# Gated MLP and sparse attention block for prompt and paged decode

A Trainium2 kernel in Tile, and a series of changes to it. Each change is traced through the code, then its result is given.

The kernel projects 64 sample tokens and 1024 prompt tokens with split high and low weights, runs a gated MLP branch and an attention branch, and ends in an output projection with a norm. TensorE accumulates in PSUM, ScalarE and VectorE evacuate and normalise, and SyncE issues the plain loads and stores. For the cached past of the eight sample sequences, `page_table` is broadcast to all partitions and turned into the gather tables `idx` and `idx3` with the help of the small constant `c_gather`, held in `onb`. In the middle phase the generators `sample_compress` and `prompt_attention` are interleaved by work counters under `tc.manual_schedule`, which fixes the order of PE, Activation and DVE. Tiles come from tagged pools, and the framework adds the semaphores that order each reader after its writer.

## The inputs

The reference program's inputs, by name, type and shape:

~~~text
x_prompt: float32 [1, 1024, 1024]
x_sample: float32 [8, 8, 1024]
cache_kv: float32 [1, 640, 128, 4, 2, 64]
state_win: float32 [1, 8, 512, 2, 2, 64]
page_table: int32 [8, 64]
norm_g: float32 [1, 1024]
w_in: float32 [1, 1024, 3352]
ln_g: float32 [1, 512]
ln_b: float32 [1, 512]
w_s: float32 [1, 8, 128, 128]
b_s: float32 [1, 8, 128]
cmp_pos: float32 [1, 2, 32, 64]
w_cmp1: float32 [1, 2, 2048, 128]
b_cmp1: float32 [1, 2, 128]
w_cmp2: float32 [1, 2, 128, 64]
w_out: float32 [1, 1024, 1024]
final_g: float32 [1024]
~~~

## The kernel

This version passes the check below. Parts that the changes do not touch are left out, as marked.

~~~python
from contextlib import ExitStack
import numpy as np
import concourse.bass as bass
import concourse.tile as tile
from concourse import mybir
from concourse.masks import make_identity
from concourse._compat import with_exitstack
F32 = mybir.dt.float32
F32R = mybir.dt.float32r
BF16 = mybir.dt.bfloat16
I32 = mybir.dt.int32
AF = mybir.ActivationFunctionType
ALU = mybir.AluOpType
AX = mybir.AxisListType
PSUM = bass.MemoryType.PSUM
DRAM = bass.MemoryType.DRAM
P = 128
SEQ = 1024
NS = 64
NB = 8
TD = 8
T = NS + SEQ
NT = 9
DM = 1024
KC = DM // P
DA = 512
HD = 64
PAST = 8192
EPS = 1e-6
NEG = -1e30
SCALE = 0.125
C_U, C_V, C_ZA, C_Q, C_KV, C_G, C_ZB = 0, 512, 1024, 1536, 2048, 2816, 2840
D_IN = 3352
TGRP = [(0, 364), (364, 362), (726, 362)]
def tok_cols(t):
    return (0, NS) if t == 0 else (NS + P * (t - 1), P)
# ... lines 37 to 44 left out
):
    nc = tc.nc
    V, A, G, TE, SY = nc.vector, nc.scalar, nc.gpsimd, nc.tensor, nc.sync
    def pool(es, name, bufs=1, space=None, side=None):
        kw = {} if space is None else {"space": space}
        if side is not None:
            kw["side"] = side
        if space is not DRAM:
            kw["reuse_waits"] = "tile"
        return es.enter_context(tc.tile_pool(name=name, bufs=bufs, **kw))
# ... lines 55 to 59 left out
    q_scr = dram.tile([2, P, 4, T], F32, name="q_scr")
    b_scr = dram.tile([P, 4, T], F32, name="b_scr")
    kcv_scr = dram.tile([SEQ, 256], F32, name="kcv_scr")
    k_scr = dram.tile([SEQ, 256], F32, name="k_scr")
    a_scr = dram.tile([P, 4, T], F32, name="a_scr")
    g_scr = dram.tile([NS, 24], F32, name="g_scr")
    cp = pool(ctx, "cp")
    ident = cp.tile([P, P], F32, name="ident")
    make_identity(nc, ident)
    identb = cp.tile([P, P], BF16, name="identb")
    V.tensor_copy(identb, ident)
    pers = pool(ctx, "pers")
    vn = pers.tile([P, NT, 256], F32, name="vn")
    gates = pers.tile([P, NT, 24], F32, name="gates")
    V.memset(gates[:, 0, :], 0.0)
    qsT = pers.tile([P, 2, 4, NS], F32, name="qsT")
    idx = pers.tile([P, 4, P], I32, name="idx")
    pgt = pers.tile([NB, 64], I32, name="pgt")
    idx3 = pers.tile([P, 64, 3], I32, name="idx3")
    gs = pers.tile([P, 4, 3], F32, name="gs")
    ks_nat = pers.tile([NS, 256], F32, name="ks_nat")
    with ExitStack() as es:
# ... lines 82 to 89 left out
        xh0 = pxT.tile([P, KC, NS + T], F32R, name="xh")
        xh = xh0[:, :, NS:]
        xl = pxT.tile([P, KC, T], F32R, name="xl")
        def rstd_of(ms):
            a, b, c = (ptmp.tile([P, NT], F32, name=f"rs{i}", tag=f"rs{i}", bufs=4)[:, :ms.shape[1]] for i in range(3))
            V.tensor_scalar(a, ms, EPS, None, op0=ALU.add)
            V.reciprocal(b, a)
            A.activation(c, b, AF.Sqrt)
            return newton(a, b, c)
        def newton(a, b, c):
            V.tensor_tensor(b, c, c, op=ALU.mult)
            V.tensor_tensor(b, b, a, op=ALU.mult)
            V.tensor_scalar(b, b, -0.5, 1.5, op0=ALU.mult, op1=ALU.add)
            V.tensor_tensor(c, c, b, op=ALU.mult)
            return c
        def load_w(c0, n, perm=None):
            wh, wl, splits = load_raw(c0, n, perm)
            for split in splits:
                split()
            return wh, wl
        def load_raw(c0, n, perm=None, low=(V, V)):
# ... lines 111 to 113 left out
            wh = pw.tile([P, KC, 280], F32R, name="wh", tag="wh")
            wl = pw.tile([P, KC, 280], F32R, name="wl", tag="wl")
            for half in range(2):
                raw = praw.tile([P, 4, 280], F32, name="wraw", tag="wraw")
# ... lines 118 to 124 left out
                def split(copy=A.copy, half=half, raw=raw):
                    ks = slice(half * 4, half * 4 + 4)
                    copy(wh[:, ks, :n], raw[:, :, :n])
                    low[half].tensor_tensor(wl[:, ks, :n], raw[:, :, :n], wh[:, ks, :n].bitcast(F32), op=ALU.subtract)
                splits.append(split)
            return wh, wl, splits
        def proj_tok(w, n, evac, tiles=(1, 2, 3, 4, 5, 6, 7, 8, 0)):
            wh, wl = w
            for t in tiles:
                c0, m = tok_cols(t)
                acc = psA.tile([P, 512], F32, name="acc", tag="acc")
                if t == 0:
                    for k in range(KC):
                        for ww in (wh, wl):
                            TE.matmul(acc[:, :n], xh0[:, k, 0:P], ww[:, k, :n], start=(k == 0 and ww is wh),
                                      stop=(k == KC - 1 and ww is wl))
                    both_ = ptmp.tile([NS, 280], F32, name="hilo", tag="hilo", bufs=1)
                    A.copy(both_[:, :n], acc[NS:, :n])
                    V.tensor_tensor(both_[:, :n], both_[:, :n], acc[:NS, :n], op=ALU.add)
                    evac(t, m, both_)
                    continue
                for i in range(3 * KC):
                    k, c = (i % KC, i // KC) if t == 1 else (i // 3, i % 3)
                    xx, ww = ((xh, wh), (xl, wh), (xh, wl))[c]
                    TE.matmul(acc[:, :n], xx[:, k, c0:c0 + P], ww[:, k, :n], start=(i == 0), stop=(i == 3 * KC - 1))
                evac(t, m, acc)
        with ExitStack() as es2:
            px = pool(es2, "px", 2)
            gB = px.tile([P, DM], F32, name="gB", bufs=1)
            table = ptmp.tile([P, 1], F32, name="table", bufs=1)
# ... lines 155 to 157 left out
            ss = px.tile([P, NT], F32, name="ss", bufs=1)
            V.memset(ss, 1.0)
            ss2 = px.tile([P, 1], F32, name="ss2", bufs=1)
            X = {}
            def load_x(t):
                n = tok_cols(t)[1]
                xt = px.tile([P, DM], F32, name="xt", tag="xt", bufs=4)
# ... lines 165 to 169 left out
            def square(t):
                n, (xt, cuts) = tok_cols(t)[1], X[t]
                sq = px.tile([P, DM], BF16, name="sq", tag="sq", bufs=1)
                for i, cs in enumerate(cuts):
                    A.activation(sq[:n, cs], xt[:n, cs], AF.Square, scale=1.0 / 32,
                                 accum_out=ss2 if i else ss[:n, t:t + 1])
            def root_a(t):
                rs = [ptmp.tile([P, NT], F32, name=f"rs{i}", tag=f"rs{i}", bufs=4)[:, :1] for i in range(3)]
                V.tensor_scalar(rs[0], ss[:, t:t + 1], EPS, ss2 if t == 1 else None, op0=ALU.add,
                                **({"op1": ALU.add} if t == 1 else {}))
                V.reciprocal(rs[1], rs[0])
                X[t] += (rs,)
            def root_b(t):
                rs = X[t][2]
                A.activation(rs[2], rs[1], AF.Sqrt)
            def norm(t):
                n, (xt, cuts, rs) = tok_cols(t)[1], X[t]
                r = newton(*rs)
                xn = px.tile([P, DM], F32, name="xn", tag="xn", bufs=3)
# ... lines 189 to 191 left out
            def x_T(t):
                (c0, n), xn = tok_cols(t), X.pop(t)
                for k4 in range(2):
                    pt = psT.tile([P, 4, P], F32, name="pt", tag="pt")
# ... lines 196 to 204 left out
            def ev_kcv(t, m, acc):
                s = ptmp.tile([P, 256], F32, name="kcv", tag="kcv")
# ... lines 207 to 256 left out
            with tc.high_priority(-3000):
                onb = px.tile([P, 9], F32, name="onb", bufs=1)
                SY.dma_start(onb[:, 8:9], c_gather[:, 8:9])
                for q in range(4):
                    for m in range(4):
                        r0 = 32 * q + 8 * m
                        SY.dma_start(onb[r0:r0 + 8, 0:8],
                                     c_gather[32 * q:32 * q + 32, 0:8].rearrange("(n m) k -> m n k", m=4)[m])
                ptb = px.tile([P, P, 4], I32, name="ptb", tag="sq", bufs=1)
                SY.dma_start(ptb.rearrange("p a b -> p (a b)"),
                             page_table.rearrange("(o b) n -> o (b n)", o=1).to_broadcast([P, NB * 64]))
                ptf = px.tile([P, P, 4], F32, name="ptf", bufs=1)
                V.tensor_copy(ptf, ptb)
                pg = px.tile([P, P], F32, name="pg", bufs=1)
                V.tensor_scalar(pg, ptf[:, :, 0], onb[:, 0:1], None, op0=ALU.mult)
                for i in range(1, 4):
                    V.scalar_tensor_tensor(pg, ptf[:, :, i], onb[:, i:i + 1], pg, op0=ALU.mult, op1=ALU.add)
                for m, c in ((0, 3), (1, 6), (2, 7)):
                    V.tensor_scalar(idx3[:, :, m].rearrange("p (a e) -> p a e", e=16),
                                    ptf.rearrange("p (a b e) i -> p a b e i", b=2, e=16)[:, :, c // 4, :, c % 4],
                                    256.0, onb[:, 8:9], op0=ALU.mult, op1=ALU.add)
                for j in range(4):
                    V.tensor_scalar(idx[:, j, :], pg, 256.0, onb[:, 4 + j:5 + j], op0=ALU.mult, op1=ALU.add)
        late = pool(es, "late")
        aT = pk1.tile([P, 4, T], F32, name="aT")
        cosB = late.tile([P, NT, 64], F32, name="cosB")
        sinB = late.tile([P, NT, 64], F32, name="sinB")
# ... lines 284 to 287 left out
        lngB = late.tile([P, 512], F32, name="lngB")
        lnbB = late.tile([P, 512], F32, name="lnbB")
        SY.dma_start(lngB, ln_g[0:1, :].to_broadcast([P, 512]))
        SY.dma_start(lnbB, ln_b[0:1, :].to_broadcast([P, 512]))
        tril = late.tile([P, P], F32, name="tril")
        SY.dma_start(tril, c_tril)
        blk = late.tile([NS, NS], F32, name="blk")
        SY.dma_start(blk, c_blk)
        bsB = late.tile([P, 4, P], F32, name="bsB")
# ... lines 297 to 299 left out
        v_sb = pool(es3, "pv").tile([P, NT, 512], F32, name="v_sb")
        def proj_col(w, nblk, evac):
            wh, wl = w
            for cb in range(nblk):
                for t0, n in TGRP:
                    acc = psA.tile([P, 512], F32, name="acc", tag="acc")
# ... lines 306 to 312 left out
        def ev_v(half):
            def f(t, m, acc):
                A.activation(v_sb[:m, t, half * 256:half * 256 + 256], acc[:m, :256], AF.Gelu_apprx_tanh)
            return f
        def ln_mix(t):
# ... lines 318 to 324 left out
            pm = psT.tile([P, 4, P], F32, name="pm", tag="pt")
# ... lines 326 to 336 left out
        def rope(dst, src, t, n, nh):
# ... lines 338 to 340 left out
            r1 = ptmp.tile([P, 4, 64], F32, name="r1", tag="r1")[:n, :nh]
            r2 = ptmp.tile([P, 4, 64], F32, name="r2", tag="r2")[:n, :nh]
# ... lines 343 to 346 left out
        def ev_kv(br):
            def f(t, m, acc):
                s = ptmp.tile([P, 128], F32, name="kraw", tag="kraw")
                o = ptmp.tile([P, 256], F32, name="krot", tag="krot")
                A.copy(s[:m], acc[:m, 0:128])
                A.copy(vn[:m, t, br * 128:br * 128 + 128], acc[:m, 128:256])
                kd = ks_nat[:, br * 128:br * 128 + 128] if t == 0 else o[:m, 0:128]
                rope(kd.rearrange("p (h d) -> p h d", d=64), s[:m].rearrange("p (h d) -> p h d", d=64), t, m, 2)
                V_ = vn[:m, t, br * 128:br * 128 + 128]
                if t == 0:
                    if br == 0:
                        SY.dma_start(kvs[:, 256:384], kd)
                        SY.dma_start(kvs[:, 384:512], V_)
                    else:
                        for b in range(NB):
                            SY.dma_start(wins[b, 504:512, 0:128], ks_nat[b * TD:(b + 1) * TD, 128:256])
                            SY.dma_start(wins[b, 504:512, 128:256], vn[b * TD:(b + 1) * TD, 0, 128:256])
                else:
                    r0 = (t - 1) * P
                    SY.dma_start(k_scr[r0:r0 + P, br * 128:br * 128 + 128], kd)
                    if br == 0:
                        SY.dma_start(kvp[r0:r0 + P, 256:384], kd)
                        SY.dma_start(kvp[r0:r0 + P, 384:512], V_)
                    elif r0 >= 512:
                        SY.dma_start(winp[r0 - 512:r0 - 512 + P, 0:128], kd)
                        SY.dma_start(winp[r0 - 512:r0 - 512 + P, 128:256], V_)
                if br == 1:
                    A.copy(gates[:m, t, :], acc[:m, 256:280])
# ... lines 375 to 377 left out
        wsT = late.tile([P, 8, P], F32, name="wsT")
        wsn = ptmp.tile([P, 8, P], F32, name="wsn", tag="wsn", bufs=1)
        SY.dma_start(wsn, w_s[0].rearrange("g t s -> t g s"))
        for g4 in range(2):
            pt = psT.tile([P, 4, P], F32, name="pt", tag="pt")
# ... lines 383 to 385 left out
        rep = late.tile([TD, NS], F32, name="rep")
        V.tensor_copy(rep.rearrange("s (b j) -> s b j", j=TD), ident[:TD, None, :TD].to_broadcast([TD, NB, TD]))
        pr = psT.tile([P, 512], F32, name="pr", tag="pt")
        w88 = late.tile([TD, 8, TD], F32, name="w88")
        V.tensor_copy(w88, wsT[:TD, :, :TD])
        TE.matmul(pr[:NS, :64], rep, w88.rearrange("s g t -> s (g t)"), start=True, stop=True)
        wbd = late.tile([NS, 8, NS], F32, name="wbd")
# ... lines 393 to 402 left out
        mv = late.tile([P, NT, 2], F32, name="mv")
        G.memset(mv, 1.0)
        ln_r = {}
        for g_ in ((1, 2, 3, 4, 5, 6, 7, 8), (0,)):
            for t in g_:
                n = tok_cols(t)[1]
                st = ptmp.tile([P, 6], F32, name="st", tag="st")
# ... lines 410 to 425 left out
        def ev_u(i, fn):
            def f(cb, t0, n, acc):
                s = puz.tile([P, 364], F32, name="uz", tag="uz", bufs=3)
                A.activation(s[:, :n], acc[:, :n], fn)
                a = aT[:, 2 * i + cb, t0:t0 + n]
                G.tensor_tensor(a, a, s[:, :n], op=ALU.mult)
            return f
# ... lines 433 to 437 left out
        cosT = pqT.tile([P, T], F32, name="cosT", bufs=1)
        sinT = pqT.tile([P, T], F32, name="sinT", bufs=1)
        SY.dma_start(cosT, c_cosT)
        SY.dma_start(sinT, c_sinT)
        def ev_q(i):
            def f(cb, t0, n, acc):
                g = 2 * i + cb
                q = pqT.tile([P, 364], F32, name="qT", tag="qT")[:, :n]
                sw = pqT.tile([P, 364], F32, name="qsw", tag="qsw")[:, :n]
                r = pqT.tile([P, 364], F32, name="qrT", tag="qrT")[:, :n]
                A.mul(q, acc[:, :n], SCALE)
                for k in range(4):
                    k2 = k ^ 1
                    A.mul(sw[32 * k:32 * k + 32], acc[32 * k2:32 * k2 + 32, :n], SCALE)
                G.tensor_tensor(r, q, cosT[:, t0:t0 + n], op=ALU.mult)
                G.tensor_tensor(sw, sw, sinT[:, t0:t0 + n], op=ALU.mult)
                G.tensor_tensor(r, r, sw, op=ALU.add)
                for j, x in ((0, q), (1, r)):
                    SY.dma_start(q_scr[j, :, g, t0:t0 + n], x)
                    if t0 == 0:
                        V.tensor_copy(qsT[:, j, g, :], x[:, 0:NS])
# ... lines 459 to 468 left out
        def ev_zb(i):
            def f(cb, t0, n, acc):
                s = puz.tile([P, 364], F32, name="uz", tag="uz", bufs=3)
                A.activation(s[:, :n], acc[:, :n], AF.Silu)
                SY.dma_start(b_scr[:, 2 * i + cb, t0:t0 + n], s[:, :n])
            return f
# ... lines 475 to 478 left out
    ocmp = pers2.tile([P, 4, 64], F32, name="ocmp")
    qb = pers2.tile([P, 2, NB, 64], F32, name="qb")
# ... lines 481 to 485 left out
    knT = pers2.tile([P, 2, NS], F32, name="knT")
    part_w = pers2.tile([P, 4, 2, 64], F32, name="part_w")
    st_w = pers2.tile([P, 4, 3, 2], F32, name="st_w")
    zlast = pers2.tile([P, 4, P], F32, name="zlast")
    def keys_T(kv_t, kt):
        pk = psP.tile([P, 4, P], F32, name="pk3", tag="p")
        for i in range(4):
            TE.transpose(pk[:, i, :], kv_t[:, i, 0:P], ident)
        A.copy(kt, pk.rearrange("p a t -> p (a t)"))
        return kt
    def probs_T(Pt, n, pT, copy=None):
        m = Pt.shape[1] // n
        pp_ = psP.tile([P, 4, P], F32, name="pp3", tag="p")
        for i in range(m):
            TE.transpose(pp_[:n, i, :], Pt[:, i * n:i * n + n], ident)
        (copy or V.tensor_copy)(pT[:n, :m], pp_[:n, :m])
        return [pT[:n, i, :] for i in range(m)]
    def weighted(o, pTs, vals, first, last):
        for i, pT in enumerate(pTs):
            for r in range(4):
                TE.matmul(o[r * 32:r * 32 + 32, :], pT[:, r * 32:r * 32 + 32],
                          vals[r // 2][i][:, (r % 2) * 64:(r % 2) * 64 + 64],
                          start=(first and i == 0), stop=(last and i == len(pTs) - 1), tile_position=(0, r * 32))
    with ExitStack() as es:
        pu = pool(es, "pu", 4)
        pt2 = pool(es, "pt2", 2)
        pat = pool(es, "pat", 2)
        c2 = pool(es, "c2")
        pr = pool(es, "pr", 4)
# ... lines 515 to 518 left out
        causb = c2.tile([P, 2, P], BF16, name="causb")
        cmask = c2.tile([P, 8, 64], F32, name="cmask")
        def load_masks():
            causf = pt2.tile([P, 2, P], F32, name="causf", tag="pc", bufs=1)
            SY.dma_start(causf, c_caus.rearrange("i q k -> q i k"))
            V.tensor_copy(causb, causf)
            SY.dma_start(cmask, c_cmask.rearrange("(t q) m -> q t m", q=P))
        imp = c2.tile([P, 512], F32, name="imp")
        sumg = c2.tile([P, 32], F32, name="sumg")
        expm = c2.tile([P, P], F32, name="expm")
# ... lines 529 to 531 left out
        pet = c2a.tile([P, 32], F32, name="pet")
        SY.dma_start(pet, cmp_pos[0].rearrange("k s (b d) -> (k s b) d", d=32))
        b1 = c2a.tile([P, 2], F32, name="b1")
        SY.dma_start(b1, b_cmp1[0].rearrange("k x -> x k"))
        pp = psP.tile([P, 512], F32, name="pp", tag="p")
        TE.transpose(pp[:32, :P], pet, ident)
        pe = c2a.tile([P, 4, 8], F32, name="pe")
        for q in range(4):
            V.tensor_copy(pe[32 * q:32 * q + 32], pp[:32, :P].rearrange("p (kr q c) -> p kr q c", q=4, c=8)[:, :, q, :])
        w2 = c2a.tile([P, 2, 64], F32, name="w2")
        SY.dma_start(w2, w_cmp2[0].rearrange("k x d -> x k d"))
        pU = c2a.tile([P, 2, 4, 4, 67], F32, name="pU", tag="kT")
# ... lines 544 to 549 left out
        for j2 in range(2):
            R = c2r.tile([P, 2, 2, 256], F32, name="Rp", tag="w1raw")
# ... lines 552 to 560 left out
        w1 = c2w.tile([P, 4, 8, P], F32, name="w1")
        pacc = psP.tile([P, 2, 2, 66], F32, name="pacc", tag="p")
# ... lines 563 to 572 left out
        bias1 = c2a.tile([P, 2], F32, name="bias1")
        V.tensor_tensor(bias1, pacc[:, :, 0, 65], b1, op=ALU.add)
        Gp = c2r.tile([P, 2, 2, 64], F32, name="Gp", tag="w1raw")
        for k in range(2):
            A.activation(Gp[:, k], pacc[:, k, :, 0:64], AF.Gelu_apprx_tanh, bias=bias1[:, k:k + 1])
        kcP = c2a.tile([P, P], F32, name="kcP")
        vcP = c2a.tile([P, P], F32, name="vcP")
        V.memset(kcP, 0.0)
        V.memset(vcP, 0.0)
        pm = psP.tile([P, 512], F32, name="pm", tag="p")
# ... lines 583 to 588 left out
        kT = c2a.tile([P, 4, SEQ], F32R, name="kT", tag="kT")
        for kt in range(8):
            if kt % 2 == 0:
                kd = c2r.tile([P, 8, 2, 64], F32, name="kd", tag="w1raw")
# ... lines 593 to 596 left out
            pk = psP.tile([P, 4, P], F32, name="pk2", tag="p")
# ... lines 598 to 603 left out
        newm = pat.tile([P, 4, NS], F32, name="newm", bufs=1)
        wmask = c2.tile([P, TD], F32, name="wmask")
        def sample_loads():
            SY.dma_start(sumg, c_sumg)
            SY.dma_start(expm, c_exp)
            SY.dma_start(newm, c_new.rearrange("r (p k) -> r p k", p=4))
            SY.dma_start(wmask, c_win)
        def sample_setup():
            pk0 = psP.tile([P, 4, P], F32, name="pk0", tag="p")
# ... lines 613 to 620 left out
        def window(p_):
            st = st_w[:, p_]
            kvw = pt2.tile([P, 2, 4, 256], F32, name="kvw", tag="G", bufs=1)
            kvt, kts = [kvw[:, b2] for b2 in range(2)], []
            for b2 in range(2):
                b = 2 * p_ + b2
                src = state_win[0, b].rearrange("t c h d -> t (c h d)")
                SY.dma_start(kvt[b2], src.rearrange("(i p) e -> p i e", p=P))
                SY.dma_start(wins[b, 0:120, :], kvt[b2][8:, 0, :])
                SY.dma_start(wins[b, 120:504, :].rearrange("(i p) e -> p i e", p=P), kvt[b2][:, 1:4, :])
            yield 0.0
            yield 0.0
            yield 0.0
            for b2 in range(2):
                kts.append(keys_T(kvt[b2], pat.tile([P, 512], F32, name="ktw", tag="WT", bufs=2)))
                yield 0.5
            pn = psP.tile([P, 512], F32, name="psn", tag="p")
            for br in range(2):
                for b2 in range(2):
                    TE.matmul(pn[b2 * 64:b2 * 64 + 64, br * NS:br * NS + NS], qb[:, 1, 2 * p_ + b2, :], knT[:, br, :],
                              start=True, stop=True)
            ps = psP.tile([P, 512], F32, name="psw", tag="p")
            for b2 in range(2):
                TE.matmul(ps[b2 * 64:b2 * 64 + 64, :], qb[:, 1, 2 * p_ + b2, :], kts[b2], start=True, stop=True)
            Sw = pat.tile([P, 512], F32, name="Sw", bufs=1)
            Sn = pat.tile([P, P], F32, name="Sn", bufs=1)
            V.tensor_tensor(Sn[:, 0:NS], pn[:, 0:NS], newm[:, p_, :], op=ALU.add)
            V.tensor_tensor(Sn[:, NS:P], pn[:, NS:P], newm[:, p_, :], op=ALU.add)
            V.reduce_max(st[:, 0], Sn.rearrange("p (a k) -> p a k", k=NS), axis=AX.X)
            V.tensor_tensor(Sw[:, 0:TD], ps[:, 0:TD], wmask, op=ALU.add)
            A.copy(Sw[:, TD:512], ps[:, TD:512])
            yield 1.2
            V.reduce_max(st[:, 1, 1:2], Sw, axis=AX.X)
            V.tensor_tensor(st[:, 0, 1:2], st[:, 0, 1:2], st[:, 1, 1:2], op=ALU.max)
            V.tensor_scalar(st[:, 2], st[:, 0], -1.0, None, op0=ALU.mult)
            s2 = pt2.tile([P, 1], F32, name="s2", tag="s2")
            A.activation(Sw, Sw, AF.Exp, bias=st[:, 2, 1:2], accum_out=s2)
            for k in range(2):
                A.activation(Sn[:, k * NS:k * NS + NS], Sn[:, k * NS:k * NS + NS], AF.Exp, bias=st[:, 2, k:k + 1],
                             accum_out=st[:, 1, k:k + 1])
            yield 0.0
            V.tensor_tensor(st[:, 1, 1:2], st[:, 1, 1:2], s2, op=ALU.add)
            pw_ = probs_T(Sw, P, pat.tile([P, 4, P], F32, name="pTw", tag="WT", bufs=2))
            pn_ = probs_T(Sn, NS, pat.tile([P, 4, P], F32, name="pTn", tag="WT", bufs=2))
            yield 0.6
            o = psP.tile([P, 512], F32, name="ow", tag="p")
            weighted(o[:, 64:128], pw_, [[kvt[b2][:, i, P:2 * P] for i in range(4)] for b2 in range(2)], True, False)
            weighted(o[:, 64:128], pn_[1:2], [[vn[:NS, 0, P:2 * P]]] * 2, False, True)
            weighted(o[:, 0:64], pn_[0:1], [[vn[:NS, 0, 0:P]]] * 2, True, True)
            yield 0.7
            V.tensor_copy(part_w[:, p_], o[:, 0:128].rearrange("p (s d) -> p s d", d=64))
        def pair_tail(p_, G2, kcT, vc):
            kc_ = pt2.tile([P, 512], F32, name="kcT", tag="kcT", bufs=2)
            pk = psP.tile([P, 512], F32, name="pk", tag="p")
# ... lines 675 to 678 left out
            vc_ = pt2.tile([P, 4, P], F32, name="vc", tag="vc", bufs=2)
            pv = psP.tile([P, 4, P], F32, name="pv", tag="p")
# ... lines 681 to 684 left out
            A.copy(vc_, pv)
            kcT.append(kc_)
            vc.append(vc_)
            yield 1.8
            if len(kcT) == 1:
# ... lines 690 to 692 left out
            ps = psP.tile([P, 512], F32, name="ps", tag="p")
            for b2 in range(2):
                TE.matmul(ps[b2 * 64:b2 * 64 + 64, :], qb[:, 0, 2 * p_ + b2, :], kcT[b2], start=True, stop=True)
            sm = pt2.tile([P, 4], F32, name="sm", tag="sm")
            V.tensor_reduce(sm[:, 1:2], ps[:, 1:512], axis=AX.X, op=ALU.max, negate=True)
            pc = pt2.tile([P, 512], F32, name="pc", tag="pc", bufs=1)
# ... lines 699 to 705 left out
            pi = psP.tile([P, 512], F32, name="pi", tag="p")
            TE.matmul(pi[32 * p_:32 * p_ + 32, :], sumg, pc, start=True, stop=True)
            V.tensor_copy(imp[32 * p_:32 * p_ + 32, :], pi[32 * p_:32 * p_ + 32, :])
            ptp = psP.tile([P, 4, P], F32, name="ptp", tag="p")
            for cc in range(4):
                TE.transpose(ptp[:, cc, :], pc[:, cc * P:(cc + 1) * P], ident)
            pcT = pt2.tile([P, 4, P], F32, name="pcT", tag="pcT", bufs=1)
            A.copy(pcT, ptp)
            yield 1.4
            po = psP.tile([P, 512], F32, name="po", tag="p")
# ... lines 716 to 724 left out
        def sample_compress():
            Rt, U = {}, {}
            later = []
            def load(qi, pi):
                b, i = quarters[qi]
                R = pr.tile([P, 2, 4, 256], F32, name="R", tag="R")
# ... lines 731 to 748 left out
            def prep(qi, kv_, pi):
                if pi == 0:
                    U[qi, kv_] = pu.tile([P, 4, 4, 129], F32, name="U", tag="U")
# ... lines 752 to 775 left out
            for qi, (b, i) in enumerate(quarters):
                acc = psC.tile([P, 2, 2, P], F32, name="acc", tag="a", bufs=2)
# ... lines 778 to 799 left out
                def evac(acc=acc, b=b, i=i, kcT=kcT, vc=vc):
                    nonlocal G2
                    if i == 0:
# ... lines 803 to 806 left out
                        G2 = pt2.tile([P, 2, 2, 512], F32, name="G", tag="G", bufs=1)
                    V.tensor_copy(G2.rearrange("p k h n -> p (k h) n")[:, :, i * P:i * P + P],
                                  acc.rearrange("p k h n -> p (k h) n"))
                    if i == 3:
                        for k in range(2):
                            A.activation(G2[:, k], G2[:, k], AF.Gelu_apprx_tanh, bias=bias1[:, k:k + 1])
                        later.append(pair_tail(b // 2, G2, kcT, vc))
            evac()
            for it in later:
                for w_ in it:
                    yield w_
            scores = pt2.tile([P, 512], F32, name="scores", tag="pc", bufs=1)
# ... lines 819 to 832 left out
            for p_ in range(4):
                pb_ = psC.tile([P, 512], F32, name="pb3", tag="a", bufs=2)
# ... lines 835 to 839 left out
        def prompt_attention():
            def prep_load(n):
                qt = order[n]
                r0 = qt * P
                qcT = pq.tile([P, 4, P], F32, name="qcT", tag="qcT", bufs=2)
                SY.dma_start(qcT, q_scr[0, :, :, NS + r0:NS + r0 + P])
                qr = pq.tile([P, 4, 2, P], F32, name="qr", tag="qr", bufs=1)
# ... lines 847 to 849 left out
                zbt = zlast if qt == order[-1] else (pq if n % 2 == 0 else pat).tile(
# ... lines 851 to 853 left out
            def prep_split(Q):
                Q["qh"] = pq.tile([P, 8, P], F32R, name="qh", tag="qh", bufs=1)
                Q["ql"] = pq.tile([P, 8, P], F32R, name="ql", tag="ql", bufs=1)
# ... lines 857 to 860 left out
            class Cmp:
                def __init__(self, Q):
                    self.Q = Q
                def scores(self, h):
                    Q = self.Q
# ... lines 866 to 868 left out
                    ps = psS.tile([P, 512], F32, name="psc", tag="s")
                    for g in range(4):
                        TE.matmul(ps[:, g * P:(g + 1) * P], Q["qcT"][:, g, :], kcP, start=True, stop=True)
                    self.pcs = pcs = pat.tile([P, 8, 64], F32, name="pcs", tag="P", bufs=8)
                    V.tensor_tensor(pcs, ps.rearrange("p (a m) -> p a m", m=64),
                                    cmask[:, Q["qt"], None, :].to_broadcast([P, 8, 64]), op=ALU.add)
                    self.st = st = pat.tile([P, 3, 8], F32, name="stc", tag="stc")
# ... lines 876 to 888 left out
                def turn(self, half):
                    if half == 0:
                        return 0.0
                    pp_ = psP.tile([P, 4, P], F32, name="ppc", tag="p")
                    for g in range(4):
                        TE.transpose(pp_[:, g, :], self.pcs.rearrange("p a m -> p (a m)")[:, g * P:(g + 1) * P], ident)
                    self.pcT = pat.tile([P, 4, P], F32, name="pcTp", tag="PT", bufs=4)
                    A.copy(self.pcT, pp_)
                    return 0.5
                def values(self, half):
                    Q = self.Q
                    if half == 0:
                        return 0.0
                    Q["o"] = psO.tile([P, 4, P], F32, name="o", tag="o")
# ... lines 903 to 905 left out
            class Att:
                def __init__(self, Q, g, br):
# ... lines 908 to 912 left out
                    self.st = pat.tile([P, 3, 2, 2], F32, name="st", tag="st", bufs=6)
                    self.Ps, self.PTs = [], {}
                def scores(self, h):
                    Q, br, st, chunks = self.Q, self.br, self.st, self.chunks
                    gh, w_, Sx, Px = self.g * 2 + h, 0.0, [], []
                    for ci, (x0, n) in enumerate(chunks):
                        ps = psS.tile([P, 512], F32, name="ps", tag="s")
# ... lines 920 to 929 left out
                        V.tensor_reduce(st[:, 0, h, ci:ci + 1], ps[:, :n], axis=AX.X, op=ALU.max, negate=True)
                        Sx.append(ps)
                        w_ += n * 0.001
                    if len(chunks) == 2:
                        V.tensor_tensor(st[:, 0, h, 0:1], st[:, 0, h, 0:1], st[:, 0, h, 1:2], op=ALU.min)
                    for ci, (x0, n) in enumerate(chunks):
                        pe_ = pat.tile([P, 512], F32, name="Pe", tag="P", bufs=8)
                        A.activation(pe_[:, :n], Sx[ci][:, :n], AF.Exp, bias=st[:, 0, h, 0:1],
                                     accum_out=st[:, 1, h, ci:ci + 1])
                        Px.append(pe_)
                    self.Ps.append(Px)
                    return w_
                def weights(self):
# ... lines 943 to 957 left out
                def turn(self, half):
                    units = [(ci, h) for ci in range(len(self.chunks)) for h in range(2)]
                    m, w_ = len(units) // 2, 0.0
                    for ci, h in units[half * m:half * m + m]:
                        n = self.chunks[ci][1]
                        pp_ = psP.tile([P, 4, P], F32, name="ppp", tag="p")
                        for a in range(n // P):
                            TE.transpose(pp_[:, a, :], self.Ps[h][ci][:, a * P:(a + 1) * P], ident)
                        pT = pat.tile([P, 4, P], F32, name="pT", tag="PT", bufs=4)
# ... lines 967 to 985 left out
            def finish(Q):
                r0 = Q["qt"] * P
                V.tensor_tensor(Q["zbt"], Q["zbt"], Q["o"], op=ALU.mult)
                if Q["qt"] != order[-1]:
                    SY.dma_start(b_scr[:, :, NS + r0:NS + r0 + P], Q["zbt"])
            steps = [(n, g, br) for n in range(8) for g, br in [(None, None)] + [(g, br) for g in range(4) for br in range(2)]]
            Qs = {0: prep_load(0)}
# ... lines 993 to 1026 left out
        ga, gb = sample_compress(), prompt_attention()
        na, nb = 256 * 1.71 * 0.97, 205.0
        ia = ib = 0.0
        with tc.manual_schedule(engines={mybir.EngineType.PE, mybir.EngineType.Activation, mybir.EngineType.DVE}):
            while ga or gb:
                if gb and (not ga or ib * na <= ia * nb):
                    w_ = next(gb, None)
                    if w_ is None:
                        gb = None
                    else:
                        ib += w_ + 0.05
                else:
                    w_ = next(ga, None)
                    if w_ is None:
                        ga = None
                        tail.append(1)
                    else:
                        ia += w_
    with ExitStack() as es:
        pwo = pool(es, "pwo")
# ... lines 1047 to 1051 left out
        pbig = [pool(es, "pbig0")]
        pkv.append(pool(es, "pkv1", 8))
        pwo2 = pool(es, "pwo2", side="right")
        pbig.append(pool(es, "pbig1", side="right"))
        fgB = p3b.tile([P, DM], F32, name="fgB", bufs=1)
        woh = pwo2.tile([P, KC, DM], F32R, name="woh")
        raws, wol = [], []
        zbs = c3.tile([P, 4, NS], F32, name="zbs")
        mts = c3.tile([P, KC, NS], F32, name="mts")
        zero = c3.tile([P, 24], F32, name="zero")
        G.memset(zero, 0.0)
        both = c3.tile([P, P], F32, name="both")
# ... lines 1064 to 1066 left out
        def at(step, fn):
            todo.setdefault(step, []).append(fn)
        def big(name):
            pbig.reverse()
            return pbig[0].tile([P, DM], F32, name=name, tag="big")
        def wo_load(k):
            raw = pwo.tile([P, DM], F32, name="wor", tag="wo", bufs=KC)
            raws.append(raw)
            if k < 4:
                SY.dma_start(raw, w_out[0, k * P:(k + 1) * P, :])
            else:
                for h in range(2):
                    r0 = DA + h * 256 + (k - 4) * 64
                    SY.dma_start(raw[h * 64:h * 64 + 64], w_out[0, r0:r0 + 64, :])
        def wo_split(k):
            raw = raws[k]
            if k:
                wol.append(pwo.tile([P, DM], F32R, name="wol", tag="wo", bufs=KC))
            else:
                wol.append(pwo1.tile([P, DM], F32R, name="wol0"))
            (A.copy if k % 2 else V.tensor_copy)(woh[:, k], raw)
            (V if k % 2 else V).tensor_tensor(wol[k], raw, woh[:, k].bitcast(F32), op=ALU.subtract)
        def rsqrt(y, x, t):
            V.tensor_scalar(t.bitcast(I32), x.bitcast(I32), 1, None, op0=ALU.logical_shift_right)
            V.tensor_scalar(y.bitcast(I32), t.bitcast(I32), -1.0, float(0x5f3759df), op0=ALU.mult, op1=ALU.add)
            for three in (3.0, 12.0, 768.0):
                V.tensor_scalar(t, x, y, y, op0=ALU.mult, op1=ALU.mult)
                V.tensor_scalar(y, t, three, y, op0=ALU.subtract, op1=ALU.mult)
        class OutTile:
            def __init__(self, t):
                self.t = t
            def load(self):
                c0 = NS + (self.t - 1) * P
                self.mt = p3b.tile([P, KC, P], F32, name="mt", tag="mt", bufs=1)
                SY.dma_start(self.mt[:, 0:4], a_scr[:, :, c0:c0 + P])
                SY.dma_start(self.mt[:, 4:8], b_scr[:, :, c0:c0 + P])
            def high(self):
                self.mh = p3b.tile([P, 64 + KC * P], F32R, name="mh", tag="mh")[:, :KC * P].rearrange(
                    "p (k t) -> p k t", t=P)
                A.copy(self.mh, self.mt)
            def low(self):
                self.ml = p3b.tile([P, 64 + KC * P], F32R, name="ml", tag="ml")[:, :KC * P].rearrange(
                    "p (k t) -> p k t", t=P)
                V.tensor_tensor(self.ml, self.mt, self.mh.bitcast(F32), op=ALU.subtract)
            def residual(self):
                self.xt = big("xo")
                SY.dma_start(self.xt, x_prompt[0, (self.t - 1) * P:self.t * P, :])
            def product(self, i):
                hf, i = divmod(i, 3 * KC)
                if i == 0:
                    self.acc = psC.tile([P, 512], F32, name="yacc", tag="a", bufs=2)
# ... lines 1118 to 1121 left out
            def add(self, hf, acc):
                x = self.xt[:, hf * 512:hf * 512 + 512]
                V.tensor_tensor(x, x, acc, op=ALU.add)
            def square(self):
                junk = p3b.tile([P, DM], BF16, name="junk", tag="junk", bufs=1)
                self.ss = p3b.tile([P, 4], F32, name="ss3", tag="ss3")
                A.activation(junk, self.xt, AF.Square, accum_out=self.ss[:, 0:1])
            def root(self, total=None):
                ss = self.ss
                V.tensor_scalar(ss[:, 1:2], ss[:, 0:1] if total is None else total, 1.0 / DM, EPS, op0=ALU.mult,
                                op1=ALU.add)
                rsqrt(ss[:, 3:4], ss[:, 1:2], ss[:, 2:3])
            def norm(self):
                xt = self.xt
                V.tensor_scalar(self.ss[:, 3:4], self.ss[:, 3:4], -1.0 / 8192, None, op0=ALU.mult)
                V.scalar_tensor_tensor(xt, xt, self.ss[:, 3:4], fgB, op0=ALU.mult, op1=ALU.mult)
                SY.dma_start(y_prompt[0, (self.t - 1) * P:self.t * P, :], xt)
        class SampleTile(OutTile):
            def __init__(self):
                self.mt = mts
            def zero(self):
                self.wh = p3b.tile([P, 64 + KC * P], F32R, name="mhs", tag="mh")
                self.wl = p3b.tile([P, 64 + KC * P], F32R, name="mls", tag="ml")
# ... lines 1145 to 1149 left out
            def residual(self):
                xf = pkv[1].tile([P, 2, 512], F32, name="xf", tag="kv")
# ... lines 1152 to 1156 left out
            def split(self, ks):
                A.copy(self.mh[:, ks], mts[:, ks])
                V.tensor_tensor(self.ml[:, ks], mts[:, ks], self.mh[:, ks].bitcast(F32), op=ALU.subtract)
            def product(self, i):
                if i == 0:
                    self.acc = psC.tile([P, 512], F32, name="yaccs", tag="a", bufs=2)
# ... lines 1163 to 1170 left out
            def finish(self):
                xt, fg = self.xt, self.fg
                junk = p3b.tile([P, DM], BF16, name="junk", tag="junk", bufs=1)
                ss = p3b.tile([P, 4], F32, name="ss3", tag="ss3")
                rs = p3b.tile([P, 4], F32, name="rs3", tag="ss3")
# ... lines 1176 to 1179 left out
                tot = psP.tile([P, 512], F32, name="tot", tag="p")
# ... lines 1181 to 1192 left out
        def load(p_, e):
            tiles = []
            for b2 in range(2):
                b = 2 * p_ + b2
                kv_t = pkv[len(taken) % 12 >= 4].tile([P, 4, 256], F32, name="kv", tag="kv")
# ... lines 1198 to 1213 left out
        def start_pair(C):
            C["part"] = p3.tile([P, 16, 64], F32, name="part", tag="part", bufs=1)
            C["st"] = p3.tile([P, 4, 18], F32, name="st3", tag="st3")
        def step_a(C, e, kts):
            p_ = C["p"]
            Sx = p3.tile([P, 512], F32, name="Sx", tag="S")
            ps = psS.tile([P, 512], F32, name="pss", tag="s")
# ... lines 1221 to 1229 left out
        def exps(C, e, Sx):
            st = C["st"]
            A.activation(Sx, Sx, AF.Exp, bias=st[:, 2, e:e + 1], accum_out=st[:, 1, e:e + 1])
        def step_b(Sx):
            return probs_T(Sx, P, p3.tile([P, 4, P], F32, name="pT3", tag="pT3", bufs=3), A.copy)
        def step_c(C, e, pTs, kvt):
            vals = [[kvt[b2][:, i, P:2 * P] for i in range(4)] for b2 in range(2)]
            if e % 8 == 0:
                C["o"] = psO.tile([P, 512], F32, name="o3", tag="o")
# ... lines 1239 to 1241 left out
        def join_a(C):
            st, sw = C["st"], st_w[:, C["p"]]
            V.tensor_copy(st[:, 0, 16:17], sw[:, 0, 0:1])
            V.tensor_reduce(st[:, 3, 0:1], st[:, 0, 0:17], axis=AX.X, op=ALU.max, negate=True)
            A.activation(st[:, 2, 0:17], st[:, 0, 0:17], AF.Exp, bias=st[:, 3, 0:1])
# ... lines 1247 to 1255 left out
        def join_b2(C):
            part, st = C["part"], C["st"]
            V.tensor_tensor(part, part, st[:, 2, 0:16].unsqueeze(2).to_broadcast([P, 16, 64]), op=ALU.mult)
        def join_b3(C):
            p_, st, part, sw = C["p"], C["st"], C["part"], st_w[:, C["p"]]
            oj = p3.tile([P, 64], F32, name="oj", tag="oj")
# ... lines 1262 to 1266 left out
        def join_c(C):
            p_ = C["p"]
            pt_ = psP.tile([P, 4, P], F32, name="ptf3", tag="p")
# ... lines 1270 to 1272 left out
            for h in range(2):
                hs = slice(h * 64, h * 64 + 64)
                for b2 in range(2):
                    ts_ = slice((2 * p_ + b2) * TD, (2 * p_ + b2) * TD + TD)
                    r_ = b2 * 64 + h * 32
                    V.tensor_tensor(mts[hs, 4:8, ts_], pt_[hs, 0, r_:r_ + 32].rearrange("p (g t) -> p g t", t=TD),
                                    zbs[hs, :, ts_], op=ALU.mult)
# ... lines 1280 to 1312 left out
        def step_k(i):
            return [keys_T(kvs_[i][b2], p3.tile([P, 512], F32, name="kt3", tag="kt3", bufs=4)) for b2 in range(2)]
# ... lines 1315 to 1332 left out
        with tc.manual_schedule(engines={mybir.EngineType.PE, mybir.EngineType.Activation, mybir.EngineType.DVE}):
            for k in range(2):
                wo_split(k)
            for i in range(n_steps + 2):
# ... lines 1337 to 1341 left out
                if i == 0:
                    kts = step_k(0)
                if i < n_steps:
                    p_, e = steps[i]
                    if e == 0:
                        start_pair(Cs[p_])
                    ca[i] = step_a(Cs[p_], e, kts)
                products(i, 0.0)
                if i + 1 < n_steps:
                    kts = step_k(i + 1)
                products(i, 0.5)
                if 1 <= i <= n_steps:
# ... lines 1354 to 1375 left out
            table = p3b.tile([P, 1], F32, name="table3", bufs=1)
# ... lines 1377 to 1384 left out
_INS = ['x_prompt', 'x_sample', 'cache_kv', 'state_win', 'page_table', 'norm_g', 'w_in', 'ln_g', 'ln_b',
        'w_s', 'b_s', 'cmp_pos', 'w_cmp1', 'b_cmp1', 'w_cmp2', 'w_out', 'final_g']
_OUTS = [((1, 1024, 1024), 'float32'), ((8, 8, 1024), 'float32'), ((1, 1, 1024, 4, 2, 64), 'float32'),
         ((1, 1, 512, 2, 2, 64), 'float32'), ((1, 8, 8, 4, 2, 64), 'float32'), ((1, 8, 512, 2, 2, 64), 'float32'),
         ((1, 8, 8, 512), 'float32')]
def _constants():
    f = np.float32
    half = HD // 2
    inv = (10000.0 ** (-np.arange(half) / half)).astype(f)
    pos = np.concatenate([np.tile(PAST + np.arange(TD), NB), np.arange(SEQ)]).astype(f)
    ang = pos[:, None] * inv
    cos, sin = np.cos(ang.astype(np.float64)).astype(f), np.sin(ang.astype(np.float64)).astype(f)
    i = np.arange(P)
    m = np.arange(64)
    r = np.arange(P)
    k = np.arange(4 * P)
    return {
        "c_cos": np.concatenate([cos, cos], 1),
        "c_sin": np.concatenate([-sin, sin], 1),
        "c_cosT": np.ascontiguousarray(np.concatenate([cos] * 4, 1).T),
        "c_sinT": np.ascontiguousarray(np.concatenate([-sin, sin] * 2, 1).T),
        "c_tril": (i[:, None] <= i[None, :]).astype(f),
        "c_blk": (i[:NS, None] // TD == i[None, :NS] // TD).astype(f),
        "c_caus": np.where(np.stack([i[None, :] <= i[:, None], i[None, :] > i[:, None]]), f(0), f(NEG)),
        "c_cmask": np.where((16 * m[None, :] + 15 <= np.arange(SEQ)[:, None]) & (m[None, :] >= 1), f(0), f(NEG)),
        "c_sumg": ((i[:, None] // 32 == np.arange(32)[None, :] // 8) & (i[:, None] % 8 == np.arange(32)[None, :] % 8))
        .astype(f),
        "c_exp": ((i[:, None] % 32 // 8 == r[None, :] // 32) & (i[:, None] % 8 == r[None, :] % 8)).astype(f),
        "c_new": np.where((k[None, :256] % 64 // 8 == 2 * (k[None, :256] // 64) + r[:, None] // 64)
                          & (k[None, :256] % 8 <= r[:, None] % 8), f(0), f(NEG)),
        "c_win": np.where(np.arange(TD)[None, :] > r[:, None] % 8, f(0), f(NEG)),
        "c_gather": np.concatenate([(i[:, None] % 4 == np.arange(4)[None, :]),
                                    2 * (i[:, None] % 32 // 4 * 16 + i[:, None] // 32 * 4 + np.arange(4)[None, :]),
                                    2 * i[:, None] + 1], 1).astype(f),
    }
def kernel(**inputs):
    import concourse.bacc as _bacc
    from concourse.bass_utils import run_bass_kernel_spmd as _run
    nc = _bacc.Bacc("TRN2", target_bir_lowering=False, num_devices=1)
    arrays, args = {}, []
    given = {name: np.ascontiguousarray(inputs[name]) for name in _INS}
    given.update(_constants())
    for name, a in given.items():
        arrays[f"in_{name}_dram"] = a
        args.append(nc.dram_tensor(f"in_{name}_dram", a.shape, mybir.dt.from_np(a.dtype), kind="ExternalInput").ap())
    for i, (shape, dtype) in enumerate(_OUTS):
        dt = mybir.dt.from_np(np.dtype(dtype))
        args.append(nc.dram_tensor(f"out_{i}_dram", shape, dt, kind="ExternalOutput").ap())
    with tile.TileContext(nc) as tc:
        tile_hymba_gmlp_nsa_decode_step(tc, *args)
    r = _run(nc, [arrays], core_ids=[0])
    return tuple(r.results[0][f"out_{i}_dram"] for i in range(len(_OUTS)))
~~~

## The check

Each version is built for the chip and then run in the instruction-level simulator with its race detector on. The run must end, and the outputs must be finite and agree with the reference within bounds. A version can fail by a data race (a PSUM bank conflict among them), a semaphore race, a deadlock, NaN or inf, wrong values, a read of memory that it has not written, or a refusal by the build. The simulator fills memory that was never written with NaN and refuses most reads of bytes that still belong to an earlier tile. Tile gives a tile its slot at its first write; tiles of one tag take their slots in the order in which the code first writes them, while other ready work may be reordered; a deadlock over slots is found when the kernel is built.

## Change 1, to the kernel above

~~~diff
--- before.py
+++ after.py
@@ -256,12 +256,7 @@
                     proj_tok(w_kv0[:2], 256, ev_kcv, (t,))
             with tc.high_priority(-3000):
                 onb = px.tile([P, 9], F32, name="onb", bufs=1)
-                SY.dma_start(onb[:, 8:9], c_gather[:, 8:9])
-                for q in range(4):
-                    for m in range(4):
-                        r0 = 32 * q + 8 * m
-                        SY.dma_start(onb[r0:r0 + 8, 0:8],
-                                     c_gather[32 * q:32 * q + 32, 0:8].rearrange("(n m) k -> m n k", m=4)[m])
+                SY.dma_start(onb, c_gather)
                 ptb = px.tile([P, P, 4], I32, name="ptb", tag="sq", bufs=1)
                 SY.dma_start(ptb.rearrange("p a b -> p (a b)"),
                              page_table.rearrange("(o b) n -> o (b n)", o=1).to_broadcast([P, NB * 64]))
@@ -1042,6 +1037,7 @@
                         tail.append(1)
                     else:
                         ia += w_
+            print("pieces", ia, na, ib, nb)
     with ExitStack() as es:
         pwo = pool(es, "pwo")
         pwo1 = pool(es, "pwo1")
~~~

The change replaces the seventeen DMAs that fill `onb` with one straight copy of `c_gather`, leaves the rows of `c_gather` as they are, and prints the piece counters. Two things are to be checked: whether `onb[:, 0:8]` holds in each partition the selector and offsets that `pg` and `idx` need there, and whether `onb[:, 8:9]` still gives `idx3` its per-partition offset.

Row r of `c_gather` has the selector `i[:, None] % 4` and the block number `i[:, None] % 32 // 4`. The removed loads copied row 32q + 4n + m into partition 32q + 8m + n, so that partition selected m and carried 2 * (16n + 4q + j). From this `pg` takes page 4a + m, and `idx` points at token 16n + 4q + j of that page.

The straight copy puts row p into partition p. Partition 1 needs selector 0 and offsets 32 + 2j; it receives selector 1 and offsets 2j, which is block 0 of page 4a + 1. Within 32 partitions, p % 4 equals p // 8 and p // 4 equals p % 8 only for p = 0 and p = 31. So 120 of the 128 partitions of `idx` name another page or block.

Column 8 is `2 * i[:, None] + 1`, copied row to partition on both sides of the diff, so `idx3` is unchanged. Every entry of `idx` is still a legal row, so nothing stops the run; the sample sequences' past is gathered in shuffled block order, and their output is wrong.

Verdict: it gives wrong values.

Result: the version gave wrong values.

~~~text
output 0 (1, 1024, 1024): relative error 7.000e-07 (under 2e-2 is asked for); farthest at (0, 177, 603): 2.2333385944366455 for 2.2333600521087646
output 1 (8, 8, 1024): relative error 4.950e-01 (under 2e-2 is asked for); farthest at (1, 3, 144): 1.7225092649459839 for -5.7704596519470215
output 2 (1, 1, 1024, 4, 2, 64): relative error 4.863e-07 (under 2e-2 is asked for); farthest at (0, 0, 170, 3, 0, 26): -2.9462645053863525 for -2.9462695121765137
output 3 (1, 1, 512, 2, 2, 64): relative error 4.935e-07 (under 2e-2 is asked for); farthest at (0, 0, 103, 0, 0, 13): -2.433444023132324 for -2.4334404468536377
output 4 (1, 8, 8, 4, 2, 64): relative error 4.830e-07 (under 2e-2 is asked for); farthest at (0, 1, 5, 0, 0, 3): 1.5934852361679077 for 1.5934813022613525
[cut]
~~~

## Change 2, to the kernel above

~~~diff
--- before.py
+++ after.py
@@ -1042,6 +1042,7 @@
                         tail.append(1)
                     else:
                         ia += w_
+            print("pieces", ia, na, ib, nb)
     with ExitStack() as es:
         pwo = pool(es, "pwo")
         pwo1 = pool(es, "pwo1")
@@ -1413,8 +1414,8 @@
         "c_new": np.where((k[None, :256] % 64 // 8 == 2 * (k[None, :256] // 64) + r[:, None] // 64)
                           & (k[None, :256] % 8 <= r[:, None] % 8), f(0), f(NEG)),
         "c_win": np.where(np.arange(TD)[None, :] > r[:, None] % 8, f(0), f(NEG)),
-        "c_gather": np.concatenate([(i[:, None] % 4 == np.arange(4)[None, :]),
-                                    2 * (i[:, None] % 32 // 4 * 16 + i[:, None] // 32 * 4 + np.arange(4)[None, :]),
+        "c_gather": np.concatenate([(i[:, None] % 32 // 8 == np.arange(4)[None, :]),
+                                    2 * (i[:, None] % 8 * 16 + i[:, None] // 32 * 4 + np.arange(4)[None, :]),
                                     2 * i[:, None] + 1], 1).astype(f),
     }
 def kernel(**inputs):
~~~

The change rewrites the formulas for the first eight columns of `c_gather`, keeps the DMAs that load it into `onb`, and prints the piece counters. Two things are to be checked: whether the sixteen loads of `onb[r0:r0 + 8, 0:8]` leave in each partition the selector and offsets that `pg` and `idx` need there, and whether column 8, which `idx3` uses, keeps its value.

The loads still copy row 32q + 4n + m of `c_gather` into partition 32q + 8m + n. The old formulas were written for that: row 4n + m gave selector m and block n, so `pg` took page 4a + m and `idx` pointed at token 16n + 4q + j. The new formulas give row r the selector r % 32 // 8 and the block r % 8. Through the same loads, the partition receives selector (4n + m) // 8 = n // 2 and block 4 * (n % 2) + m.

Partition 8 has q = 0, m = 1, n = 0 and reads row 1: it gets selector 0 and offsets 32 + 2j where selector 1 and 2j belong. The values agree only where 4n + m equals 8m + n, at 0 and 31 of each 32, so 120 partitions of `idx` address another page or block.

Column 8 keeps `2 * i[:, None] + 1` and its own DMA, so `idx3` stays right. The wrong entries of `idx` are legal rows, so the run ends, with the sample sequences' past gathered in shuffled order and their output wrong.

Verdict: it gives wrong values.

Result: the version gave wrong values.

~~~text
output 0 (1, 1024, 1024): relative error 7.000e-07 (under 2e-2 is asked for); farthest at (0, 177, 603): 2.2333385944366455 for 2.2333600521087646
output 1 (8, 8, 1024): relative error 4.893e-01 (under 2e-2 is asked for); farthest at (2, 2, 534): 4.674310684204102 for -3.98533296585083
output 2 (1, 1, 1024, 4, 2, 64): relative error 4.863e-07 (under 2e-2 is asked for); farthest at (0, 0, 170, 3, 0, 26): -2.9462645053863525 for -2.9462695121765137
output 3 (1, 1, 512, 2, 2, 64): relative error 4.935e-07 (under 2e-2 is asked for); farthest at (0, 0, 103, 0, 0, 13): -2.433444023132324 for -2.4334404468536377
output 4 (1, 8, 8, 4, 2, 64): relative error 4.830e-07 (under 2e-2 is asked for); farthest at (0, 1, 5, 0, 0, 3): 1.5934852361679077 for 1.5934813022613525
[cut]
~~~

## Change 3, to the kernel above

~~~diff
--- before.py
+++ after.py
@@ -256,12 +256,7 @@
                     proj_tok(w_kv0[:2], 256, ev_kcv, (t,))
             with tc.high_priority(-3000):
                 onb = px.tile([P, 9], F32, name="onb", bufs=1)
-                SY.dma_start(onb[:, 8:9], c_gather[:, 8:9])
-                for q in range(4):
-                    for m in range(4):
-                        r0 = 32 * q + 8 * m
-                        SY.dma_start(onb[r0:r0 + 8, 0:8],
-                                     c_gather[32 * q:32 * q + 32, 0:8].rearrange("(n m) k -> m n k", m=4)[m])
+                SY.dma_start(onb, c_gather)
                 ptb = px.tile([P, P, 4], I32, name="ptb", tag="sq", bufs=1)
                 SY.dma_start(ptb.rearrange("p a b -> p (a b)"),
                              page_table.rearrange("(o b) n -> o (b n)", o=1).to_broadcast([P, NB * 64]))
@@ -1042,6 +1037,7 @@
                         tail.append(1)
                     else:
                         ia += w_
+            print("pieces", ia, na, ib, nb)
     with ExitStack() as es:
         pwo = pool(es, "pwo")
         pwo1 = pool(es, "pwo1")
@@ -1413,8 +1409,8 @@
         "c_new": np.where((k[None, :256] % 64 // 8 == 2 * (k[None, :256] // 64) + r[:, None] // 64)
                           & (k[None, :256] % 8 <= r[:, None] % 8), f(0), f(NEG)),
         "c_win": np.where(np.arange(TD)[None, :] > r[:, None] % 8, f(0), f(NEG)),
-        "c_gather": np.concatenate([(i[:, None] % 4 == np.arange(4)[None, :]),
-                                    2 * (i[:, None] % 32 // 4 * 16 + i[:, None] // 32 * 4 + np.arange(4)[None, :]),
+        "c_gather": np.concatenate([(i[:, None] % 32 // 8 == np.arange(4)[None, :]),
+                                    2 * (i[:, None] % 8 * 16 + i[:, None] // 32 * 4 + np.arange(4)[None, :]),
                                     2 * i[:, None] + 1], 1).astype(f),
     }
 def kernel(**inputs):
~~~

The change loads `onb` with one straight DMA of `c_gather`, rewrites the formulas for the first eight columns of `c_gather`, and prints the piece counters. Two things are to be checked: whether the new formulas give each partition of `onb[:, 0:8]` the same values as the old strided loads did, and whether the single DMA covers all nine columns, including the offset that `idx3` reads.

In the version without the change, the loads copy row 32q + 4n + m into partition 32q + 8m + n. The old row gives selector (4n + m) % 4 = m and offsets 2 * (16n + 4q + j). The new formulas are evaluated at row p = 32q + 8m + n, which the straight copy puts into partition p. There p % 32 // 8 = m, p % 8 = n and p // 32 = q, so the selector is m and the offsets are 2 * (16n + 4q + j). With q and m below 4 and n below 8, this covers all 128 partitions, and `pg` and `idx` get the same numbers.

The concatenation has 4 + 4 + 1 = 9 columns and 128 rows, the shape of `onb`, `[P, 9]`, so one DMA writes every element. Column 8 keeps `2 * i[:, None] + 1` and lands row to partition, as its separate load did, so `idx3` adds the same offset. The VectorE reads of `onb` depend on that DMA, and the framework makes them wait for its completion. The largest constant is 255, exact in F32; the added `print` issues no instruction.

Verdict: it passes the check.

Result: the version passed the check.
